# A change to a kernel

A Trainium2 kernel in raw Bass. Each change is traced through the code before it is run; then its result is given, and at the end why.

## The inputs

From the reference program:

~~~python
D_MODEL = 1024
BATCH = 1
SEQ = 256
DEPTH = 2
HEAD_DIM = 64
A_HEADS = D_MODEL // 256
B_HEADS = D_MODEL // 256
C_HEADS = D_MODEL // 128
A_WIDTH = A_HEADS * HEAD_DIM
B_WIDTH = B_HEADS * HEAD_DIM
C_WIDTH = C_HEADS * HEAD_DIM
D_MIX = A_WIDTH + B_WIDTH + C_WIDTH
CHUNK = 128
LN_EPS = 1e-5
RW_DECAY_LORA = 64
RW_A_LORA = 64
RW_GATE_LORA = 128
GN_EPS = 64e-5
C_KV_GROUPS = 2
C_Q_PER_GROUP = C_HEADS // C_KV_GROUPS
C_KV_WIDTH = C_KV_GROUPS * HEAD_DIM
CMP_BLOCK = 32
CMP_STRIDE = 16
CMP_HIDDEN = 2 * HEAD_DIM
SLC_BLOCK = 64
SLC_TOPK = 16
WINDOW = 512
Q_BLOCK = 128
NEG_INF = -1e30
FORCE = 1e4
ROPE_THETA = 500000.0
ROPE_DIM = HEAD_DIM // 4
D_FF = 2816
N_EXPERTS = 8
TOP_K = 2
PLE_DIM = 256
RMS_EPS = 1e-6
N_DENSE = (DEPTH + 1) // 2
N_MOE = DEPTH // 2
A_SIZES = (A_WIDTH, A_WIDTH)
B_SIZES = (B_WIDTH, B_WIDTH, B_WIDTH, RW_DECAY_LORA, RW_A_LORA, RW_GATE_LORA)
C_SIZES = (C_WIDTH,) + (C_KV_WIDTH,) * 6 + (3 * C_HEADS,)
A_COLS = 2 * A_WIDTH
NA_HEADS = 8
def setup_inputs(seed=0):
    out = dict(first_inputs(seed))
    for name, value in second_inputs(seed + 1).items():
        if name != "x":
            out[name + "_2"] = value
    return out
def setup_inputs(seed=0):
    import zlib
    import numpy as np
    out = dict(_drawn_inputs(seed))
    spreads = {}
    factors = {'b_gate_2': 8.0,
     'final_g_2': 7.627,
     'na_rpb_2': 12.928,
     'diff_lambda_2': 5.977,
     'diff_subln_g_2': 4.792,
     'gqa_sink_2': 8.0,
     'router_b': 3.525}
    for name, (base, spread) in spreads.items():
        noise = np.random.default_rng([zlib.crc32(name.encode()), seed]).standard_normal(out[name].shape)
        drawn = base * np.exp(spread * noise) if base else spread * noise
        out[name] = __import__('jax').numpy.asarray(drawn.astype(out[name].dtype))
    for name, factor in factors.items():
        out[name] = (out[name] * factor).astype(out[name].dtype)
    return out
~~~

## The kernel

This version passes the check below. Parts that the changes do not touch are left out, as marked.

~~~python
from contextlib import ExitStack
import math
import numpy as np
import concourse.bass as bass
from concourse import mybir
F32 = mybir.dt.float32
F32R = mybir.dt.float32r
I32 = mybir.dt.int32
ACT = mybir.ActivationFunctionType
ALU = mybir.AluOpType
AX = mybir.AxisListType
P = 128
DM = 1024
SEQ = 256
NBLK = SEQ // P
KT = DM // P
# ... lines 17 to 19 left out
CH = FT // 2
NE = 8
PLE = 256
NLAYER = 2
# ... lines 24 to 37 left out
SLAB = 2048
# ... lines 39 to 43 left out
    def __init__(self, nc, ctx, name, step=1):
        self.sem, self.base, self.step = ctx.enter_context(nc.semaphore(name)), 0, step
# ... lines 46 to 51 left out
        self.counter, self.base, self.names, self.at = counter, counter.base, list(names), 0
# ... lines 53 to 60 left out
    half, exact = 16, 8
# ... lines 62 to 124 left out
    def slab(self, n, inner):
        rows = SLAB // inner
        return self.ring[:, n % SLOTS, 0:rows * inner].rearrange("p (a b) -> p a b", b=inner)
    def loads_until(self, n):
        return sum(self.plan[m] is not None for m in range(n % SLOTS, n + 1, SLOTS))
    def arrived(self, n):
        return self.loaded[n % SLOTS].sem, 16 * self.loads_until(n)
    def load(self, sp, n, src=None):
        src = self.plan[n] if src is None else src
        sp.dma_start(self.ring[:, n % SLOTS, 0:src.shape[1]], src).then_inc(self.loaded[n % SLOTS].sem, 16)
    def stream(self, sp, name, used, stop=None):
        first, last = self.range[name]
        until = min(last + SLOTS, len(self.plan))
        if stop is not None:
            until = min(until, first + stop)
        if self.stop_at is not None:
            until = min(until, max(self.stop_at, last))
        while self.next < until:
            n = self.next
            if self.plan[n] is not None:
                if n - SLOTS >= first:
                    sp.wait_ge(*used(n - SLOTS - first))
                self.load(sp, n)
            self.next += 1
class Core:
    def __init__(self, nc, ctx, arg):
        self.nc, self.ctx, self.arg, self.count = nc, ctx, arg, 0
# ... lines 152 to 155 left out
        self.hnT = None
        self.cols1 = self.sb("cols1", [P, vec_width(VEC1)])
# ... lines 158 to 162 left out
        self.bank = [self.psum[:, 512 * i:512 * (i + 1)] for i in range(8)]
# ... lines 164 to 167 left out
        self.product, self.act_stored, self.dve_stored = sig("product"), sig("act_stored"), sig("dve_stored")
# ... lines 169 to 181 left out
        self.rope_step, self.bias_step = sig("rope_step"), sig("bias_step")
        self.scratch_io, self.moved = sig("scratch_io", 16), sig("moved", 16)
        self.ks_moved, self.kw_moved = sig("ks_moved", 16), sig("kw_moved", 16)
# ... lines 185 to 187 left out
    def tmp(self, ctx, name, shape, dt=F32):
        self.count += 1
        return ctx.enter_context(self.nc.sbuf_tensor(f"{name}_{self.count}", shape, dt))
    def new_hnT(self, ctx):
        self.hnT = self.tmp(ctx, "hnT", [P, KT, SEQ])
    def c(self, name):
        at, rows, width = CONST_AT[name]
        if at < KEPT_W:
            return self.const[0:rows, at:at + width]
        return self.const1[0:rows, at - KEPT_W:at - KEPT_W + width]
# ... lines 198 to 201 left out
    K.n_sums = n_parts
# ... lines 203 to 211 left out
VEC1 = [("g_mix", 8), ("g_ffn", 8), ("g_ple", 8), ("rw_mu", 8), ("rw_w0", 2), ("rw_a0", 2), ("rw_k_k", 2),
        ("rw_k_a", 2), ("rw_r_k", 2), ("nsa_cmp_pos", 16)]
VEC2 = [("norm_g_2", 24), ("b_gate_2", 24), ("diff_subln_g_2", 1)]
def vec_at(table, name, layer):
    at = 0
    for n, rows in table:
        if n == name:
            return NLAYER * at + layer * rows
        at += rows
    raise KeyError(name)
# ... lines 222 to 233 left out
    parts = {
        "ln": np.concatenate([over(get("gm_ln_g")), over(get("gm_ln_b"))], axis=1),
        "ws": get("gm_ws").transpose(2, 0, 1).reshape(P, RH * P),
        "lora_up": np.concatenate([get("rw_w_up"), get("rw_a_up")], axis=0),
        "g_up": get("rw_g_up"),
        "gn": np.concatenate(gn, axis=0),
# ... lines 240 to 244 left out
    return np.concatenate([parts[name] for name, _ in PARAMS], axis=1)
def row_to_all(t, offset, n, parts=P):
    return bass.AP(tensor=t.tensor, offset=offset, ap=[[0, parts], [1, n]])
def setup_stage(K, T):
    nc, arg, W = K.nc, K.arg, K.weights
# ... lines 250 to 258 left out
            sp.dma_start(K.cols1[:, :], arg["cols1"]).then_inc(K.inputs_in.sem, 16)
# ... lines 260 to 286 left out
    for dst, src in moves:
# ... lines 288 to 290 left out
    def __init__(self, K, ctx, gain_at, cols, banks, parts=None):
        self.K, self.banks, self.parts, self.n_sums = K, banks, parts, K.n_sums
# ... lines 293 to 296 left out
        at = SEQ if self.banks[kt] in self.banks[0:kt] else 0
        return self.K.bank[self.banks[kt]][:, at:at + SEQ]
    def sum(self, v):
        K = self.K
        K.nc.vector.tensor_reduce(self.stat[:, 0, :], K.sums[:, :, 0:self.n_sums], AX.X, ALU.add).then_inc(K.norm_summed.sem, 1)
    def root(self, a):
        K = self.K
# ... lines 304 to 307 left out
        K = self.K
# ... lines 309 to 311 left out
            K.nc.vector.tensor_scalar(self.diag[:, blk, :], K.c("ident"), self.stat[:, 2, blk:blk + 1], None,
                                      ALU.mult).then_inc(K.norm_diag.sem, 1)
    def turn(self, t, kt):
        K = self.K
        for k in range(kt):
            if self.banks[k] == self.banks[kt]:
                t.wait_ge(*K.norm_low(k + 1))
        for blk in range(NBLK):
            if kt == 0:
                t.wait_ge(*K.norm_diag(blk + 1))
            last = K.nc.tensor.matmul(self.out(kt)[:, blk * P:(blk + 1) * P], K.h[:, blk, kt * P:(kt + 1) * P],
                                      self.diag[:, blk, :], start=True, stop=True)
        last.then_inc(K.norm_turned.sem, 1)
    def high(self, a, kt):
        K = self.K
        a.wait_ge(*K.norm_turned(kt + 1))
        K.nc.scalar.activation(self.parts[0][:, kt, :], self.out(kt), ACT.Copy, scale=self.gain(kt)).then_inc(K.norm_high.sem, 1)
    def low(self, v, kt):
        K = self.K
        v.wait_ge(*K.norm_high(kt + 1))
        K.nc.vector.scalar_tensor_tensor(self.parts[1][:, kt, :], self.out(kt), self.gain(kt), as_f(self.parts[0][:, kt, :]),
                                         ALU.mult, ALU.subtract).then_inc(K.norm_low.sem, 1)
    def whole(self, a, kt):
        K = self.K
        a.wait_ge(*K.norm_turned(kt + 1))
        K.nc.scalar.activation(K.hnT[:, kt, :], self.out(kt), ACT.Copy, scale=self.gain(kt)).then_inc(K.norm_low.sem, 1)
    def ready(self, t, kt):
        t.wait_ge(*self.K.norm_low(kt + 1))
    def done(self):
        K = self.K
        for s, n in ((K.norm_summed, 1), (K.norm_root, 1), (K.norm_diag, NBLK), (K.norm_turned, KT), (K.norm_low, KT)):
            s.advance(n)
        if self.parts:
            K.norm_high.advance(KT)
def norm_rows_stage(K, rows, gain, at_sync):
    nc = K.nc
    ctx = ExitStack()
# ... lines 349 to 391 left out
def product3(nc, out, steps, ready=None):
    n = 3 * len(steps)
    j = 0
    for k, ((ah, al), (bh, bl)) in enumerate(steps):
        if ready:
            ready(k)
        for a, b in ((ah, bh), (ah, bl), (al, bh)):
            last = nc.tensor.matmul(out, a, b, start=(j == 0), stop=(j == n - 1))
            j += 1
    return last
class SplitSlabs:
    def __init__(self, K, ctx, name, used, slots=2, widths=None, tiles=None, places=None):
        self.K, self.used, self.widths, self.tiles = K, used, widths or {}, tiles or {}
        first, until = K.weights.range[name]
        self.places = [first + n for n in places or range(until - first)]
        self.count, self.slots = len(self.places), slots
        self.parts = [K.tmp(ctx, n, [P, slots, SLAB], F32R) for n in ("slab_high", "slab_low")]
# ... lines 409 to 417 left out
    def high(self, a, n):
        if n < self.count:
            a.wait_ge(*self.K.weights.arrived(self.places[n]))
            if n >= self.slots:
                a.wait_ge(*self.used(n - self.slots))
            for out, raw in zip(self.pieces(self.of(self.parts[0], n), n), self.pieces(self.raw(n), n)):
                self.K.nc.scalar.activation(out, raw, ACT.Copy).then_inc(self.K.split_hi.sem, 1)
    def low(self, v, n):
        if n < self.count:
            pieces = zip(*(self.pieces(t, n) for t in (self.of(self.parts[1], n), self.raw(n), self.of(self.parts[0], n))))
            for k, (out, raw, hi) in enumerate(pieces):
                v.wait_ge(self.K.split_hi.sem, self.hi + (n + KT // 2 if n else k + 1))
                self.K.nc.vector.tensor_tensor(out, raw, as_f(hi), ALU.subtract).then_inc(self.K.split_lo.sem, 1)
# ... lines 431 to 443 left out
    def split(self, n):
        return self.K.split_lo.sem, self.lo + n + KT // 2
    def ready(self, t, n):
        if n:
            t.wait_ge(*self.split(n))
            return None
        def wait(k):
            if k % 2 == 0:
                t.wait_ge(self.K.split_lo.sem, self.lo + k // 2 + 1)
        return wait
    def both(self, n):
        return [self.of(part, n) for part in self.parts]
    def done(self):
        self.K.split_hi.advance(self.count + KT // 2 - 1)
        self.K.split_lo.advance(self.count + KT // 2 - 1)
def dense_ffn_stage(K, name, weight, factor, gain_at, cols):
    nc, W = K.nc, K.weights
    first, last_slab = W.range[name]
# ... lines 462 to 466 left out
    ctx = ExitStack()
    with ctx:
        hn = hn_parts(K, ctx)
        norm = NormTurn(K, ctx, gain_at, cols, (0, 1, 2, 3, 6, 7, 0, 1), hn)
        gate, gate_sum, lift = (K.tmp(ctx, n, [P, 3, SEQ]) for n in ("gate_act", "gate_sum", "lift"))
# ... lines 472 to 474 left out
        high = K.tmp(ctx, "weight_high", [P, 2, 3, KT * P], F32R)
        low = K.tmp(ctx, "weight_low", [P, 2, 3, KT * P], F32R)
# ... lines 477 to 497 left out
        with nc.Block() as block:
# ... lines 499 to 532 left out
            def tile_down(t, i=None, opens=False, closes=False):
# ... lines 534 to 536 left out
                parts = list(enumerate(((hid_hi, hi), (hid_hi, lo), (hid_lo, hi))))
# ... lines 538 to 655 left out
        at, view = 0, {}
# ... lines 657 to 671 left out
        self.table = sb("bias_table", [32, 12])
        self.bias_rows = sb("bias_rows", [12, 512])
# ... lines 674 to 679 left out
        self.qT = sb("qT", [P, 8, SEQ])
        self.yT = sb("yT", [P, 8, SEQ])
        self.cmp_hidden = sb("cmp_hidden", [P, 2, 2 * NCMP])
        self.kcT = sb("kcT", [P, 2, SEQ])
        self.cmp_in = sb("cmp_in", [P, 2, 3, SEQ])
        self.vrows = sb("vrows", [P, 2, NBLK, P])
        self.gates = sb("gates", [P, NBLK, 24])
# ... lines 687 to 691 left out
def rope_programs(K, T, turns):
# ... lines 693 to 695 left out
    low = two_pi - hi - mid
# ... lines 697 to 706 left out
        for part in (hi, mid, low):
# ... lines 708 to 720 left out
def quad(par):
# ... lines 722 to 731 stand in the diff
    return n if n < HELD_AT else n + N_HELD
def project_stage(K, T, name, layer):
    nc, W = K.nc, K.weights
    first, _ = W.range[name]
    first_layer = layer == 0
# ... lines 737 to 744 stand in the diff
    def stored(n):
        return K.act_stored(by_act.index(n) + 1) if n in by_act else K.dve_stored(by_dve.index(n) + 1)
    def made(n):
        return K.product(job[n] + 1)
    bank_of = lambda n: K.bank[5 + job[n] % 3]
    ctx = ExitStack()
    with ctx:
        sb = lambda n, shape: K.tmp(ctx, n, shape)
        held = [K.ring_buf[:, (first + HELD_AT + n) % SLOTS, :] for n in range(N_HELD)]
        kcT = T.kcT
        hn = hn_parts(K, ctx)
        norm = NormTurn(K, ctx, vec_at(VEC1, "g_mix", layer), K.cols1, BLOCK1_NORM_BANKS, hn)
        S = SplitSlabs(K, ctx, name, used=lambda n: made(DENSE_JOBS[n]), widths={11: 24}, places=[place_of(n) for n in range(12)])
# ... lines 758 to 777 left out
        low_gate = AkT[:, :, :].rearrange("p c n -> p (c n)")
# ... lines 779 to 784 stand in the diff
        pos = vec_at(VEC1, "nsa_cmp_pos", layer)
        two = lambda bank, b=SEQ: bank[:, 0:2 * b].rearrange("p (a b) -> p a b", b=b)
# ... lines 787 to 791 left out
        ident = lambda par: K.c("ident")[quad(par), quad(par)]
# ... lines 793 to 795 left out
        bank = K.bank
# ... lines 797 to 805 left out
        dve = Steps(K.dve_step, ["low", "gate", "squares", "run", "run_prev", "clamped", "v", "inputs", ("mask", 0), "AkT",
                                 ("X", 1, 0), ("X", 1, 1), ("X", 2, 0), ("X", 2, 1), "gm_var", ("X", 3, 0), ("X", 3, 1), "RbT",
                                 "v_normed", ("X", 4, 0), ("X", 4, 1), "RkT", ("X", 5, 0), ("X", 5, 1), ("X", 6, 0), ("X", 6, 1)]
                    + [(n, c) for c in chunks for n in ("rhs", "S") if (n, c) != ("S", NRC - 1)] + ["gn_var"])
        pool = Steps(K.pool_step, [("mask", i) for i in levels] + ["shift_ready"])
        with nc.Block() as block:
            @block.sync
            def _(sp):
                def used(n):
                    return S.split(n if n < HELD_AT else n - N_HELD)
                W.stream(sp, name, used, stop=HELD_AT + 2 * N_HELD + 8)
                sp.wait_ge(*stored("kv"))
                for which in range(2):
                    for g in range(2):
                        src = kcT[g * HD:(g + 1) * HD, which, :]
# ... lines 821 to 828 stand in the diff
                    write_scratch(K, T, sp)
            @block.tensor
            def _(t):
                mm = nc.tensor.matmul
                def take_bank(n):
                    if job[n] >= 3:
                        t.wait_ge(*stored(jobs[job[n] - 3]))
                    return bank_of(n)
                def dense(n, half):
                    i = dense_at[n]
                    out, w = bank_of(n), S.both(i)
                    ready = None
# ... lines 841 to 862 stand in the diff
                    for c in chunks:
# ... lines 864 to 868 left out
                def products(n):
                    left, right, b = pairs_of[n]
# ... lines 871 to 887 left out
                def gate_rows():
                    t.wait_ge(*act("gate"))
# ... lines 890 to 895 left out
                def norms():
                    t.wait_ge(*dve("squares"))
                    mm(bank[4][:, :], K.c("per_head"), sq.rearrange("p a b -> p (a b)"), start=True, stop=True).then_inc(*pe.mark("norms"))
# ... lines 899 to 937 left out
                def mixed():
# ... lines 939 to 947 left out
                    last.then_inc(K.product.sem, 1)
                def rotate(n):
                    out, at = take_bank(n), rope_tile[n]
                    if at < 4:
# ... lines 952 to 960 stand in the diff
                        take_bank("compress")
                        t.wait_ge(*K.moved(8))
                    src = W.range[f"compress{layer}"][0] + N_HELD + which
                    if at == 0:
                        t.wait_ge(*W.arrived(src))
# ... lines 966 to 970 left out
                    if k == 7:
                        last.then_inc(K.product.sem, 1)
# ... lines 973 to 976 left out
                def chunk_rhs(c):
                    t.wait_ge(*dve(("S", c - 1)))
# ... lines 979 to 988 left out
                def chunk_out(c):
                    t.wait_ge(*act(("U", c)))
                    if c < NRC - 1:
# ... lines 992 to 996 left out
                        last.then_inc(*pe.mark(("S", c)))
# ... lines 998 to 1025 left out
                t.wait_ge(*dve("inputs"))
# ... lines 1027 to 1031 left out
                dense("q1", 0)
                level_left(1)
                t.wait_ge(*act("bonus"))
# ... lines 1035 to 1056 stand in the diff
                mixed()
                level_right(4)
                rotate("rope2")
                level_left(5)
                t.wait_ge(*dve("RkT"))
                for m in range(2 * NRC):
                    for par in PARITIES:
# ... lines 1064 to 1069 stand in the diff
                t.wait_ge(*dve(("X", NLEV, 0)))
                t.wait_ge(*dve(("X", NLEV, 1)))
# ... lines 1072 to 1086 left out
                chunk_solve(3)
# ... lines 1088 to 1095 stand in the diff
                def store(n):
                    a.wait_ge(*made(n))
                    src = bank_of(n)
                    if n in zb_tile:
                        ins = copy(T.zb[:, zb_tile[n]:zb_tile[n] + 2, 1:SEQ + 1], two(src))
                    elif n in ("u", "v"):
# ... lines 1102 to 1112 stand in the diff
                        for which in range(2):
# ... lines 1114 to 1121 left out
                def copy_rows(n):
                    _, dst, b = rows_of[n]
                    a.wait_ge(*pe(n))
                    copy(dst, bank[b][:, :].rearrange("p (c n) -> p c n", n=P)).then_inc(*act.mark(n))
                def left_parts(i):
                    for h in halves:
                        a.wait_ge(*pe(("NX", i, h)))
                        copy(NX[:, 2 * h:2 * h + 2, :], bank[h][:, 0:SEQ].rearrange("p (c n) -> p c n", n=P)).then_inc(*act.mark(("NX", i, h)))
# ... lines 1130 to 1134 left out
                a.wait_ge(*dve("low"))
                nc.scalar.activation(low, z[0:HD, 6, :], ACT.Tanh).then_inc(*act.mark("tanh"))
                a.wait_ge(*dve("gate"))
                nc.scalar.activation(gate_in, z[:, 7, :], ACT.Sigmoid).then_inc(*act.mark("gate"))
# ... lines 1139 to 1149 left out
                copy(g_rows, two(bank[2])).then_inc(*act.mark("g"))
# ... lines 1151 to 1165 left out
                copy(NT, bank[0][:, :].rearrange("p (c n) -> p c n", n=P)).then_inc(*act.mark("NT"))
                a.wait_ge(*pe("bonus"))
                copy(bonus[:, :], bank[4][:, 0:2 * NRC]).then_inc(*act.mark("bonus"))
# ... lines 1169 to 1171 left out
                S.high(a, 10)
# ... lines 1173 to 1179 stand in the diff
                left_parts(4)
                store("gates")
                left_parts(5)
                a.wait_ge(*pe("Z"))
                a.wait_ge(*stored("rope2"))
                copy(Z[:, :, :], bank[4][:, :].rearrange("p (c n) -> p c n", n=P)).then_inc(*act.mark("Z"))
                for c in chunks:
                    a.wait_ge(*pe(("U", c)))
                    copy(U[:, c % 2, :, :], bank[1][:, 0:P].rearrange("p (t d) -> p t d", d=HD)).then_inc(*act.mark(("U", c)))
# ... lines 1189 to 1211 left out
            def _(v):
# ... lines 1213 to 1218 left out
                def shift_tokens(n):
                    at = zb_tile[n]
                    v.wait_ge(*stored(n))
# ... lines 1222 to 1233 left out
                def store(n):
                    v.wait_ge(*made(n))
# ... lines 1236 to 1244 stand in the diff
                        at = rope_tile[n]
                        over = lambda table: table[:, :].unsqueeze(1).broadcast_to([P, 2, SEQ])
                        old = T.qT[:, at:at + 2, :]
# ... lines 1248 to 1261 left out
                low_part.then_inc(*dve.mark("low"))
                gate_part.then_inc(*dve.mark("gate"))
# ... lines 1264 to 1282 left out
                nc.vector.tensor_scalar(sq, two(bank[4]), 1e-24, None, ALU.max).then_inc(*dve.mark("clamped"))
                S.low(v, 5)
                shift_tokens("z2")[1].then_inc(*dve.mark("v"))
# ... lines 1286 to 1302 left out
                mult(KdT, KdT, Wi).then_inc(*dve.mark("inputs"))
# ... lines 1304 to 1317 left out
                v.wait_ge(*stored("v"))
# ... lines 1319 to 1338 left out
                L(mult(cen[:, :, :], cen[:, :, :], every(0)))
# ... lines 1340 to 1352 stand in the diff
                for c in chunks:
# ... lines 1354 to 1368 left out
                    v.wait_ge(*pe(("S", c)))
# ... lines 1370 to 1376 left out
                    last.then_inc(*dve.mark(("S", c)))
# ... lines 1378 to 1389 left out
                L(mult(all_m(Y), all_m(Y), spread(stat[:, 0, :])))
# ... lines 1391 to 1397 stand in the diff
    K.act_stored.advance(len(by_act))
    K.dve_stored.advance(len(by_dve))
    K.moved.advance(8)
# ... lines 1401 to 1403 left out
def first_steps(t, S, norm):
    for kt in range(4):
        norm.turn(t, kt)
    arrived = S.ready(t, 0)
# ... lines 1408 to 1413 left out
def add_product_stage(K, name, leftT, factor=1.0):
    nc, W = K.nc, K.weights
    first, _ = W.range[name]
    n_slabs = DM // 256
    with nc.Block() as block:
# ... lines 1419 to 1429 left out
        def _(pe):
            for n in range(n_slabs):
                pe.wait_ge(*W.arrived(first + n))
                w = W.slab(first + n, 256)
                for b in range(NBLK):
# ... lines 1435 to 1437 left out
                    last.then_inc(K.product.sem, 1)
# ... lines 1439 to 1454 left out
def nsa_stage(K, T, layer):
    nc, W = K.nc, K.weights
    name = f"w_out{layer}"
    first, _ = W.range[name]
    U, LEAD, NP, NPT = 6 * 4, 2, 3, 6
# ... lines 1460 to 1467 left out
    half = lambda t, j: t[j * HD:(j + 1) * HD]
    rows_of = lambda blk: slice(blk * P, (blk + 1) * P)
    Y = T.zb.rearrange("p a b -> p (a b)")[:, 1536:2048].rearrange("p (c n) -> p c n", n=P)
    ctx = ExitStack()
    with ctx:
# ... lines 1473 to 1509 left out
        with nc.Block() as block:
# ... lines 1511 to 1515 left out
            def _(t):
                mm = nc.tensor.matmul
# ... lines 1518 to 1525 left out
                def turn(u):
                    t.wait_ge(*nm_(u + 1))
                    if u:
                        t.wait_ge(*st(u))
                    else:
                        t.wait_ge(*act("vcmp"))
                    for j in range(2):
                        for kb in range(blocks_of(u)):
                            last = nc.tensor.transpose(turned_at(u, j, kb, turned_bank),
                                                       prob[:, u % NP, j, kb * P:min((kb + 1) * P, keys_of(u))], K.c("ident"))
                    last.then_inc(tu.sem, 1)
# ... lines 1537 to 1676 left out
        self.slab = [sig(f"expert_slab{s}", 16) for s in range(SLOTS)]
        self.placed, self.weighed, self.gathered = sig("placed"), sig("weighed"), sig("gathered")
        self.x_high, self.x_low = sig("x_high"), sig("x_low")
        self.high = [sig(f"expert_high{k}") for k in range(3)]
        self.low = [sig(f"expert_low{k}") for k in range(3)]
        self.used = [sig(f"expert_used{k}") for k in range(3)]
# ... lines 1683 to 1689 left out
    ctx = ExitStack()
    with ctx:
        rows = K.tmp(ctx, "hn_rows", [P, NBLK, DM])
# ... lines 1693 to 1699 left out
        table = K.tmp(ctx, "item_table", [1, 32], I32)
# ... lines 1701 to 1704 left out
    ctx = ExitStack()
# ... lines 1706 to 1708 left out
        lg, first, second, a = sb("logits", be), sb("first", be), sb("second", be), sb("route_tmp", be)
# ... lines 1710 to 1784 left out
def moe_experts(K, rows, slot_of, gate_of, table):
    nc, arg, W, M = K.nc, K.arg, K.weights, K.moe
    high, low, used = M.high, M.low, M.used
# ... lines 1788 to 1792 left out
    ctx = ExitStack()
    with ctx:
# ... lines 1795 to 1799 left out
        gate, hidden = sb("expert_gate", [P, 2, 256]), sb("expert_hidden", [P, 256])
# ... lines 1801 to 1807 left out
        with nc.Block() as block:
# ... lines 1809 to 1833 left out
            def _(t):
# ... lines 1835 to 1859 left out
                def turn(c, i):
                    t.wait_ge(M.hid.sem, i * CH + (c + 1))
                    for j in range(2):
                        last = nc.tensor.transpose(K.bank[4][:, j * P:(j + 1) * P], hidden[:, j * P:(j + 1) * P], K.c("ident"))
                    last.then_inc(M.turned.sem, 1)
# ... lines 1865 to 2027 left out
def ple_stage(K, T, layer, name):
    nc, W = K.nc, K.weights
    first, _ = W.range[name]
    n_slabs = DM // 256
    proj_bank = (4, 5, 0, 1)
    parts = [(0, (0, 1), 6), (1, (0, 1), 7), (2, (0, 1), 2), (3, (0,), 3), (3, (1,), 4)]
# ... lines 2034 to 2040 stand in the diff
                   + [("gate", i) for i in range(2, count)])
        act = Steps(K.act_step, [("gate", i) for i in every])
        dve = Steps(K.dve_step, [("mixed", i) for i in every])
        rows = lambda b: slice(b * SEQ, (b + 1) * SEQ)
        over = lambda blocks: slice(blocks[0] * SEQ, (blocks[-1] + 1) * SEQ)
# ... lines 2046 to 2052 stand in the diff
                    sp.dma_start(dst, src).then_inc(K.params_in.sem, 16)
            @block.tensor
            def _(t):
                def proj(n):
# ... lines 2057 to 2060 left out
                                                    w[:, kt, n * 256:(n + 1) * 256], start=(kt == 0), stop=(kt == 1))
# ... lines 2062 to 2077 stand in the diff
                proj(1)
                for kt in range(4):
                    norm.turn(t, kt)
# ... lines 2081 to 2086 left out
                t.wait_ge(*dve(("mixed", 0)))
                gates(4)
# ... lines 2089 to 2096 stand in the diff
                    nc.scalar.activation(gate[:, n, over(blocks)], K.bank[bank][:, over(blocks)], ACT.Sigmoid).then_inc(*act.mark(("gate", i)))
                def squares(i):
                    n, blocks, bank = parts[i]
                    a.wait_ge(*K.h_added(i + 1))
                    for b in blocks:
                        add_square(K, b, n, n_slabs, K.bank[bank][:, rows(b)])
# ... lines 2103 to 2108 stand in the diff
                load_sqrt(K)
                squares(count - 1)
            @block.vector
# ... lines 2112 to 2118 stand in the diff
                    nc.vector.tensor_tensor(mixed, mixed, K.bank[proj_bank[n]][:, over(blocks)], ALU.mult).then_inc(*dve.mark(("mixed", i)))
                    v.wait_ge(*dve(("mixed", i)))
# ... lines 2121 to 2126 stand in the diff
class Block2Tensors:
    def __init__(self, K, ctx):
# ... lines 2129 to 2136 left out
        parts = sb("branch_parts", [P, 2, 4, SEQ], F32R)
# ... lines 2138 to 2152 left out
N_PROJECT = 15
# ... lines 2154 to 2161 left out
PIECE_AT = [sum(PIECES_OF[:i]) for i in range(len(MIXER_JOBS) + 1)]
PIECE_OWNER = [i for i, n in enumerate(PIECES_OF) for _ in range(n)]
PIECE_SLOTS = 6
FIRST_STEP_JOB = 6
N_UNITS = 24
def mixer_stage(K, T, name, layer):
    nc, W = K.nc, K.weights
    first, _ = W.range[name]
# ... lines 2170 to 2176 left out
    NP, NPT, NS = 2, 2, 8
# ... lines 2178 to 2185 left out
    with ctx:
        sb = lambda n, shape, dt=F32: K.tmp(ctx, n, shape, dt)
        hn = hn_parts(K, ctx)
        norm = NormTurn(K, ctx, vec_at(VEC2, "norm_g_2", layer) + KT, K.cols2, NORM_BANKS, hn)
        high, low = (sb(n, [P, PIECE_SLOTS, SLAB // 2], F32R) for n in ("slab_high", "slab_low"))
        gate, half_bias = sb("branch_gate", [P, 3, 2, SEQ]), sb("half_bias", [P, 24])
# ... lines 2192 to 2204 left out
        by_act = [i for i, (kind, b, n) in enumerate(jobs) if kind == "gate" or (i < N_PROJECT and i % 2 == 0)]
        by_dve = [i for i in range(n_jobs) if i not in by_act]
        def stored(i):
            return K.act_stored(by_act.index(i) + 1) if i in by_act else K.dve_stored(by_dve.index(i) + 1)
# ... lines 2209 to 2246 left out
        with nc.Block() as block:
            @block.sync
            def _(sp):
# ... lines 2250 to 2252 left out
                used = lambda n: split_done(PIECE_AT[n + 1] - 1)
# ... lines 2254 to 2261 left out
            def _(t):
                mm = nc.tensor.matmul
                def ready(i, kt):
                    q = PIECE_AT[i] + kt // 4
                    if i == 0:
                        if kt % 2 == 0:
                            t.wait_ge(*K.split_lo(kt // 2 + 1))
                        norm.ready(t, kt)
                        if 1 <= kt <= 4:
                            norm.turn(t, kt + 3)
                    elif kt % 4 == 0:
                        t.wait_ge(*split_done(q))
                def dense(i, half):
# ... lines 2275 to 2315 left out
                def turn(u):
                    t.wait_ge(*nm_(u + 1))
                    if u:
                        t.wait_ge(*st(u))
                    for j in maps(u):
                        for kb in blocks:
                            last = nc.tensor.transpose(turned_bank[:, (2 * j + kb) * P:(2 * j + kb + 1) * P],
                                                       prob[:, u % NP, j, at(kb)], K.c("ident"))
                    last.then_inc(tu.sem, 1)
# ... lines 2325 to 2376 left out
                def split(i):
                    for q in pieces_by(i):
                        owner = PIECE_OWNER[q]
                        if q == PIECE_AT[owner]:
                            a.wait_ge(*W.arrived(first + owner))
                        if q >= PIECE_SLOTS:
                            a.wait_ge(*K.product(PIECE_OWNER[q - PIECE_SLOTS] + 1))
                        copy(high_piece(q), raw_piece(q)).then_inc(K.split_hi.sem, 1)
                def store(i):
                    if i not in by_act:
                        return
                    kind, b, c = jobs[i]
                    a.wait_ge(*K.product(i + 1))
                    if kind != "gate":
                        copy_out(i, copy).then_inc(K.act_stored.sem, 1)
                        return
                    m = 4 * b + c
                    if m >= 3:
                        a.wait_ge(*stored(JOB_AT["branch", (m - 3) // 4, (m - 3) % 4]))
                    for j in range(2):
                        col = b * KT + 2 * c + j
                        last = nc.scalar.activation(gate[:, m % 3, j, :], dense_bank(i)[:, j * SEQ:(j + 1) * SEQ], ACT.Tanh,
                                                    bias=half_bias[:, col:col + 1], scale=0.5)
                    last.then_inc(K.act_stored.sem, 1)
# ... lines 2401 to 2462 left out
            def _(v):
                L = lambda ins: link(v, K.dve_chain, ins)
                def split(i):
                    for q in pieces_by(i):
                        v.wait_ge(*K.split_hi(q + 3))
                        nc.vector.tensor_tensor(low_piece(q), raw_piece(q), as_f(high_piece(q)),
                                                ALU.subtract).then_inc(K.split_lo.sem, 1)
                def store(i):
                    if i not in by_dve:
                        return
                    kind, b, c = jobs[i]
                    v.wait_ge(*K.product(i + 1))
                    if kind != "branch":
                        copy_out(i, nc.vector.tensor_copy).then_inc(K.dve_stored.sem, 1)
                        return
                    m = 4 * b + c
                    v.wait_ge(*stored(JOB_AT["gate", b, c]))
                    out = T.mergedT[:, 2 * c:2 * c + 2, :]
                    dst = gate[:, m % 3, :, :] if b else out
                    ins = nc.vector.scalar_tensor_tensor(dst, gate[:, m % 3, :, :], 1.0, halves(dense_bank(i)), ALU.add, ALU.mult)
                    if b:
                        L(ins)
                        ins = nc.vector.tensor_tensor(out, out, dst, ALU.add)
                    ins.then_inc(K.dve_stored.sem, 1)
# ... lines 2487 to 2671 left out
def hn_parts(K, ctx):
    both = K.tmp(ctx, "hnT_parts", [P, KT, 2, SEQ], F32R)
    return both[:, :, 0, :], both[:, :, 1, :], both
def block1(K, tensors, arg):
# ... lines 2676 to 2678 left out
    for l in range(NLAYER):
# ... lines 2680 to 2682 left out
            nsa_stage(K, T, l)
# ... lines 2684 to 2694 stand in the diff
        dense_ffn_stage(K, f"ffn2{l}{j}", [by_slab(arg[n][l, j]) for n in ("ffn_w_gate_2", "ffn_w_up_2", "ffn_w_down_2")], 0.5,
                        vec_at(VEC2, "norm_g_2", l) + 2 * j * KT, K.cols2)
# ... lines 2697 to 2711 left out
def column_slabs(w):
    *lead, rows, cols = w.shape
    n = cols // 256
    t = w[..., 0:n * 256].reshape(-1, rows // P, P, n, 256).transpose(0, 3, 2, 1, 4)
    return np.ascontiguousarray(t).reshape(*lead, n, P, rows // P * 256)
# ... lines 2717 to 2724 left out
def kernel(**inputs):
# ... lines 2726 to 2728 left out
    arrays, arg = {}, {}
    for name in NAMES:
        arrays[f"in_{name}"] = np.ascontiguousarray(inputs[name])
# ... lines 2732 to 2737 stand in the diff
    both = np.stack([np.asarray(inputs[name])[0].reshape(NE, 2, KT // 2, P, CH, 256) for name in ("moe_w1", "moe_w3")], axis=5)
# ... lines 2739 to 2748 left out
    for name, a in arrays.items():
        arg[name[3:]] = nc.dram_tensor(name, a.shape, mybir.dt.from_np(a.dtype), kind="ExternalInput").ap()
    scratch = {"bias_scratch": (12, 512), "skew_scratch": (P, 12 * 512), "na_scratch": (NLAYER, 64, 3720)}
    for name, shape in scratch.items():
        arg[name] = nc.dram_tensor(name, shape, F32, kind="Internal").ap()
# ... lines 2754 to 2757 left out
~~~

## The check

Each version is built for the chip and then run in the instruction-level simulator with its race detector on. The run must end, and the outputs must be finite and agree with the reference within bounds. A version can fail by a data race, a semaphore race, a deadlock, NaN or inf, wrong values, a read of memory that it has not written, or a refusal by the build. The simulator fills memory that was never written with NaN and refuses most reads of bytes that still belong to an earlier tile. The race detector takes semaphore waits and drains, with what follows from them, as order. Queue order serves between TensorE's matmuls and transposes, except in the row-tile case below; on another engine it does not order a compute instruction's write after an earlier compute instruction's read, whatever the distance. It also counts as data races, when nothing orders them, two engines on one PSUM bank and 32-partition quadrant, reads included; two matmuls from different row tiles of one tiling mode into one bank and quadrant; and two Pool instructions in which different Q7 cores both read or both write the same 16 partitions, the cores being counted from each operand's start partition. A wait on an engine's compute instruction covers its earlier compute instructions. Most reads of SBUF or PSUM bytes last written under another tensor's name are refused, padding included.

## Change 1, to the kernel above

~~~diff
--- before.py
+++ after.py
@@ -722,10 +722,11 @@
     return slice(par * HD, (par + 1) * HD)
 PARITIES = range(2)
 NORM_BANKS = (4, 5, 6, 7, 2, 3, 4, 5)
-BLOCK1_JOBS = ["z3", "z1", "z0", "z2", "u", "v", "kv", "q0", "q1", "ks", "rope0", "kw", "rope1", "gates", "mix", "rope2", "rope3",
-               "compress"]
-DENSE_JOBS = ["z3", "z1", "z0", "z2", "u", "v", "kv", "q0", "q1", "ks", "kw", "gates"]
+BLOCK1_JOBS = ["z3", "z1", "z0", "z2", "u", "v", "kv", "q0", "q1", "keys", "rope0", "rows", "rope1", "gates", "mix", "rope2",
+               "gate_rows", "rope3", "compress"]
+DENSE_JOBS = ["z3", "z1", "z0", "z2", "u", "v", "kv", "q0", "q1", "keys", "rows", "gates"]
 DENSE_COLUMNS = [5, 3, 2, 4, 0, 1, 8, 6, 7, 9, 10, 11]
+KV_AT = 9 * 256
 HELD_AT = 6
 N_HELD = 3
 def place_of(n):
@@ -737,8 +738,8 @@
     jobs = BLOCK1_JOBS
     job = {n: i for i, n in enumerate(jobs)}
     dense_at = {n: i for i, n in enumerate(DENSE_JOBS)}
-    by_act = ["z3", "z1", "z0", "z2", "u", "v", "kv", "ks", "gates", "compress"]
-    by_dve = ["q0", "q1", "rope0", "kw", "rope1", "mix", "rope2", "rope3"]
+    by_act = ["z3", "z1", "z0", "z2", "u", "v", "kv", "keys", "gates", "compress"]
+    by_dve = ["q0", "q1", "rope0", "rows", "rope1", "mix", "rope2", "gate_rows", "rope3"]
     zb_tile = {"z0": 0, "z1": 2, "z2": 4, "z3": 6}
     q_tile = {"q0": 0, "q1": 2}
     rope_tile = {"rope0": 0, "rope1": 2, "rope2": 4, "rope3": 6}
@@ -779,6 +780,7 @@
         low, gate_in = low_gate[0:HD, 0:SEQ], low_gate[:, SEQ:2 * SEQ]
         run_prev, gn_sq = sig, NX
         turns = shift[:, 0:2, :].rearrange("p c n -> p (c n)")
+        gateT = T.kcT[0:24, 0, :]
         rotated = Z[:, :, :].rearrange("p (a b) n -> p a (b n)", a=2)
         rope_by_vector, rope_by_scalar = rope_programs(K, T, turns) if first_layer else (None, None)
         col = lambda n, j: K.cols1[:, vec_at(VEC1, n, layer) + j:vec_at(VEC1, n, layer) + j + 1]
@@ -821,8 +823,8 @@
                         sp.dma_start(T.cmp_in[0:HD, which, g, :], src).then_inc(K.moved.sem, 16)
                         sp.dma_start(T.cmp_in[HD:P, which, g, 0:SEQ - 1], src[:, 1:SEQ]).then_inc(K.moved.sem, 16)
                 W.stream(sp, name, used)
-                for n, tile, there in (("ks", 4, K.ks_moved), ("kw", 6, K.kw_moved)):
-                    sp.wait_ge(*stored(n))
+                sp.wait_ge(*stored("keys"))
+                for tile, there in ((4, K.ks_moved), (6, K.kw_moved)):
                     sp.dma_start(T.qT[0:HD, tile + 1, :], T.qT[HD:P, tile, :]).then_inc(there.sem, 16)
                     sp.dma_start(T.qT[HD:P, tile + 1, :], T.qT[0:HD, tile, :]).then_inc(there.sem, 16)
                 if first_layer:
@@ -841,22 +843,13 @@
                     if half == 0:
                         take_bank(n)
                         ready = S.ready(t, i) if i else first_steps(t, S, norm)
-                    if n in ("ks", "kw") and half == 0:
-                        parts = [(out[:, 0:SEQ], "w", slice(0, P))]
-                    elif n in ("ks", "kw"):
-                        parts = [(out[:, SEQ + b * P:SEQ + (b + 1) * P], b, slice(P, 2 * P)) for b in range(NBLK)]
-                    elif n == "v":
-                        parts = [(out[:, half * SEQ:(half + 1) * SEQ], half, slice(0, 256))]
-                    elif n == "gates":
-                        parts = [(out[:, half * 24:(half + 1) * 24], half, slice(0, 24))]
-                    else:
-                        parts = [(out[:, half * SEQ:(half + 1) * SEQ], "w", slice(half * P, (half + 1) * P))]
-                    for dst, left, cols in parts:
-                        tokens = slice(None) if left == "w" else slice(left * P, (left + 1) * P)
-                        steps = [([part[:, kt, cols] for part in w], [x[:, kt, tokens] for x in hn[0:2]]) for kt in range(KT)]
-                        last = product3(nc, dst, steps if left == "w" else [(x, y) for y, x in steps], ready)
-                        ready = None
-                    if half:
+                    by_row = n in ("v", "rows")
+                    cols = slice(0, 24) if n == "gates" else slice(0, 256) if by_row else slice(half * P, (half + 1) * P)
+                    tokens = slice(half * P, (half + 1) * P) if by_row else slice(None)
+                    dst = out[0:24, 0:SEQ] if n == "gates" else out[:, half * SEQ:(half + 1) * SEQ]
+                    steps = [([part[:, kt, cols] for part in w], [x[:, kt, tokens] for x in hn[0:2]]) for kt in range(KT)]
+                    last = product3(nc, dst, [(x, y) for y, x in steps] if by_row else steps, ready)
+                    if half or n == "gates":
                         last.then_inc(K.product.sem, 1)
                 def turn_rows(n):
                     src, _, b = rows_of[n]
@@ -952,9 +945,15 @@
                         t.wait_ge(*stored("q0" if at == 0 else "q1"))
                     else:
                         t.wait_ge(*(K.ks_moved if at == 4 else K.kw_moved)(2))
-                        t.wait_ge(*stored("ks" if at == 4 else "kw"))
+                        t.wait_ge(*stored("keys"))
                     mm(out[:, :], K.c("rotate"), T.qT[:, at:at + 2, :].rearrange("p a b -> p (a b)"),
                        start=True, stop=True).then_inc(K.product.sem, 1)
+                def turn_gates():
+                    out = take_bank("gate_rows")
+                    t.wait_ge(*stored("gates"))
+                    for b in range(NBLK):
+                        last = nc.tensor.transpose(out[:, b * 24:(b + 1) * 24], gateT[:, b * P:(b + 1) * P], K.c("ident")[0:24, 0:24])
+                    last.then_inc(K.product.sem, 1)
                 def compress_part(k):
                     which, at = divmod(k, 4)
                     if k == 0:
@@ -1035,22 +1034,21 @@
                 turn_rows("B")
                 dense("q1", 1)
                 level_right(1)
-                dense("ks", 0)
+                dense("keys", 0)
                 level_left(2)
                 t.wait_ge(*act("B"))
                 turn_rows("Kd")
-                dense("ks", 1)
+                dense("keys", 1)
                 level_right(2)
                 rotate("rope0")
-                dense("kw", 0)
+                dense("rows", 0)
                 level_left(3)
                 t.wait_ge(*act("Kd"))
                 products("RbT")
-                dense("kw", 1)
+                dense("rows", 1)
                 level_right(3)
                 rotate("rope1")
                 dense("gates", 0)
-                dense("gates", 1)
                 level_left(4)
                 t.wait_ge(*dve("RbT"))
                 products("RkT")
@@ -1064,6 +1062,7 @@
                         last = mm(bank[4][quad(par), m * HD:(m + 1) * HD], mat(AkT, m)[quad(par)], mat(V, m)[quad(par)],
                                   start=True, stop=True)
                 last.then_inc(*pe.mark("Z"))
+                turn_gates()
                 rotate("rope3")
                 level_right(5)
                 compress_part(0)
@@ -1088,8 +1087,7 @@
                 chunk_out(3)
                 compress_part(7)
                 if first_layer:
-                    t.wait_ge(*stored("rope2"))
-                    mm(bank_of("rope2")[0:12, :], T.table[:, :], K.c("bucket"), start=True, stop=True).then_inc(K.bias_step.sem, 1)
+                    mm(bank[0][0:12, :], T.table[:, :], K.c("bucket"), start=True, stop=True).then_inc(K.bias_step.sem, 1)
             @block.scalar
             def _(a):
                 copy = lambda out, src: nc.scalar.activation(out, src, ACT.Copy)
@@ -1102,11 +1100,11 @@
                         ins = nc.scalar.activation((T.uT if n == "u" else T.v)[:, :, :], two(src), ACT.Gelu_apprx_tanh)
                     elif n == "kv":
                         ins = copy(kcT[:, :, :], two(src))
-                    elif n == "ks":
-                        copy(T.qT[:, 4, :], src[:, 0:SEQ])
-                        ins = copy(T.vrows[:, 0, :, :], two(src[:, SEQ:2 * SEQ], P))
+                    elif n == "keys":
+                        ins = copy(T.qT[:, 4:8:2, :], two(src))
                     elif n == "gates":
-                        ins = nc.scalar.activation(T.gates[:, :, :], two(src, 24), ACT.Sigmoid)
+                        a.wait_ge(*K.moved(8))
+                        ins = nc.scalar.activation(gateT, src[0:24, 0:SEQ], ACT.Sigmoid)
                     else:
                         sums = src[:, 0:6 * NCMP].rearrange("p (w n) -> p w n", w=2)
                         link(a, K.act_chain, copy(by_pos[:, :], sums[:, :, 2 * NCMP]))
@@ -1173,7 +1171,7 @@
                 left_parts(2)
                 copy_rows("Kd")
                 S.high(a, 11)
-                store("ks")
+                store("keys")
                 a.wait_ge(*dve("gm_var"))
                 nc.scalar.activation(gm_stat[:, 2, :], gm_stat[:, 1, :], ACT.Sqrt).then_inc(*act.mark("gm_root"))
                 left_parts(3)
@@ -1236,9 +1234,10 @@
                     src = bank_of(n)
                     if n in q_tile:
                         ins = nc.vector.tensor_copy(T.qT[:, q_tile[n]:q_tile[n] + 2, :], two(src))
-                    elif n == "kw":
-                        nc.vector.tensor_copy(T.qT[:, 6, :], src[:, 0:SEQ])
-                        ins = nc.vector.tensor_copy(T.vrows[:, 1, :, :], two(src[:, SEQ:2 * SEQ], P))
+                    elif n == "rows":
+                        ins = nc.vector.tensor_copy(T.vrows.rearrange("p w b n -> p b w n"), src[:, :].rearrange("p (b w n) -> p b w n", b=NBLK, w=2))
+                    elif n == "gate_rows":
+                        ins = nc.vector.tensor_copy(T.gates[:, :, :], two(src, 24))
                     elif n == "mix":
                         ins = mult(T.yT[:, 0:2, :], T.uT[:, :, :], two(src))
                     else:
@@ -1340,13 +1339,14 @@
                 nc.vector.tensor_tensor(T.v[:, :, :], cen[:, :, :], every(1), ALU.add).then_inc(*dve.mark("v_normed"))
                 for h in halves:
                     inverse(3, h)
-                store("kw")
+                store("rows")
                 masked("RkT", RkT, "until").then_inc(*dve.mark("RkT"))
                 store("rope1")
                 for h in halves:
                     inverse(4, h)
                 store("mix")
                 store("rope2")
+                store("gate_rows")
                 for h in halves:
                     inverse(5, h)
                 v.wait_ge(*act("Z"))
@@ -1391,7 +1391,7 @@
                 nc.vector.tensor_tensor(Y, Y, shift[:, :, :], ALU.add)
                 if first_layer:
                     v.wait_ge(*K.bias_step(1))
-                    nc.vector.tensor_tensor(T.bias_rows[:, :], bank_of("rope2")[0:12, :], K.c("rel_mask"), ALU.add).then_inc(K.bias_step.sem, 1)
+                    nc.vector.tensor_tensor(T.bias_rows[:, :], bank[0][0:12, :], K.c("rel_mask"), ALU.add).then_inc(K.bias_step.sem, 1)
     S.done()
     norm.done()
     K.product.advance(len(jobs))
@@ -2034,7 +2034,10 @@
     count, every = len(parts), range(len(parts))
     ctx = ExitStack()
     with ctx:
-        norm = NormTurn(K, ctx, vec_at(VEC1, "g_ple", layer), K.cols1, (0, 1, 2, 3, 0, 1, 2, 3))
+        hn = hn_parts(K, ctx)
+        norm = NormTurn(K, ctx, vec_at(VEC1, "g_ple", layer), K.cols1, (0, 1, 2, 3, 0, 1, 2, 3), hn)
+        S = SplitSlabs(K, ctx, name, used=lambda n: pe(("gate", n)))
+        S.count = n_slabs
         gate = K.tmp(ctx, "ple_gate", [P, DM // 256, NBLK * SEQ])
         following = T.loads(K.arg, layer + 1) if layer + 1 < NLAYER else []
         pe = Steps(K.pe_step, [("proj", 0), ("proj", 1), ("gate", 0), ("gate", 1), ("proj", 2), ("proj", 3)]
@@ -2046,7 +2049,7 @@
         with nc.Block() as block:
             @block.sync
             def _(sp):
-                W.stream(sp, name, lambda n: pe(("gate", n if n < n_slabs - 1 else count - 1)) if n < n_slabs else pe(("proj", n_slabs - 1)))
+                W.stream(sp, name, lambda n: S.split(n) if n < n_slabs else pe(("proj", n_slabs - 1)))
                 if following:
                     sp.wait_ge(*pe(("proj", n_slabs - 1)))
                 for dst, src in following:
@@ -2062,16 +2065,15 @@
                     last.then_inc(*pe.mark(("proj", n)))
                 def gates(i):
                     n, blocks, bank = parts[i]
-                    t.wait_ge(*W.arrived(first + n))
-                    w = W.slab(first + n, 256)
+                    arrived, w = S.ready(t, n), S.both(n)
+                    def ready(kt):
+                        arrived(kt)
+                        norm.ready(t, kt)
+                        if 1 <= kt <= 4:
+                            norm.turn(t, kt + 3)
                     for b in blocks:
-                        for kt in range(KT):
-                            if n == 0 and b == 0:
-                                norm.ready(t, kt)
-                            last = nc.tensor.matmul(K.bank[bank][:, rows(b)], K.hnT[:, kt, b * P:(b + 1) * P], w[:, kt, :],
-                                                    start=(kt == 0), stop=(kt == KT - 1))
-                            if n == 0 and b == 0 and kt + 4 < KT:
-                                norm.turn(t, kt + 4)
+                        steps = [([x[:, kt, b * P:(b + 1) * P] for x in hn[0:2]], [part[:, kt, :] for part in w]) for kt in range(KT)]
+                        last = product3(nc, K.bank[bank][:, rows(b)], steps, ready if n == 0 and b == 0 else None)
                     last.then_inc(*pe.mark(("gate", i)))
                 t.wait_ge(*W.arrived(first + n_slabs))
                 proj(0)
@@ -2089,8 +2091,10 @@
             @block.scalar
             def _(a):
                 norm.root(a)
+                S.high(a, 0)
                 for kt in range(KT):
-                    norm.whole(a, kt)
+                    norm.high(a, kt)
+                S.high(a, 1)
                 def sigmoid(i):
                     n, blocks, bank = parts[i]
                     a.wait_ge(*pe(("gate", i)))
@@ -2103,6 +2107,7 @@
                 for i in every:
                     if i == count - 1:
                         squares(i - 1)
+                    S.high(a, i + 2)
                     sigmoid(i)
                     if 0 < i < count - 1:
                         squares(i - 1)
@@ -2112,7 +2117,12 @@
             def _(v):
                 norm.sum(v)
                 norm.scales(v)
+                S.low(v, 0)
+                for kt in range(KT):
+                    norm.low(v, kt)
+                S.low(v, 1)
                 for i, (n, blocks, bank) in enumerate(parts):
+                    S.low(v, i + 2)
                     v.wait_ge(*act(("gate", i)))
                     v.wait_ge(*pe(("proj", n)))
                     mixed = gate[:, n, over(blocks)]
@@ -2121,6 +2131,7 @@
                     part = K.h[:, blocks[0]:blocks[-1] + 1, n * 256:(n + 1) * 256]
                     nc.vector.tensor_tensor(part, part, mixed.rearrange("p (b c) -> p b c", c=SEQ), ALU.add).then_inc(K.h_added.sem, 1)
     norm.done()
+    S.done()
     K.h_added.advance(count)
     K.params_in.advance(len(following))
 LAMBDA_INIT = [0.8 - 0.6 * math.exp(-0.3 * l) for l in range(NLAYER)]
@@ -2684,11 +2695,11 @@
         if l == 0:
             dense_ffn_stage(K, "dense", [by_slab(arg[n][0]) for n in ("ffn_w1", "ffn_w3", "ffn_w2")], 1.0,
                             vec_at(VEC1, "g_ffn", l), K.cols1)
-        with ExitStack() as ctx:
-            K.new_hnT(ctx)
-            if l == 1:
+        if l == 1:
+            with ExitStack() as ctx:
+                K.new_hnT(ctx)
                 moe_stage(K, T, l)
-            ple_stage(K, T, l, f"ple{l}")
+        ple_stage(K, T, l, f"ple{l}")
     row_norm_stage(K, arg["g_final"], True)
 def block2(K, arg):
     def ffn(l, j):
@@ -2732,6 +2743,9 @@
     for names, lay in ((COLUMN_SLABS, column_slabs), (ROW_SLABS, row_slabs), (WHOLE_SLABS, whole_slab)):
         for name in names:
             arrays[f"in_{name}"] = lay(np.asarray(inputs[name]))
+    w_in = np.array(inputs["w_in"])
+    w_in[:, :, KV_AT + P:KV_AT + 3 * P] = w_in[:, :, KV_AT + P:KV_AT + 3 * P].reshape(NLAYER, DM, 2, P)[:, :, ::-1].reshape(NLAYER, DM, 2 * P)
+    arrays["in_w_in"] = column_slabs(w_in)
     rest = np.asarray(inputs["w_in"])[:, :, D_IN // 256 * 256:]
     arrays["in_w_in_rest"] = whole_slab(rest)
     arrays["in_moe_w2"] = arrays["in_moe_w2"].reshape(NE * CH, P, SLAB)
~~~

### Trace

1. Hunks in order.
- Job tables: `ks`/`kw` become `keys`/`rows`; `gate_rows` is inserted at index 16, giving 19 jobs.
- `by_act`/`by_dve` follow the new names; `gateT = T.kcT[0:24, 0, :]` is added.
- Sync waits once for `keys`, then does four qT moves.
- `dense` loses its special column lists; `gates` becomes one half with a [24, 256] output.
- `turn_gates` transposes gateT back to rows. The bias matmul moves to bank 0.
- The ACT and DVE stores follow.
- ple: `hn_parts`, `SplitSlabs` and `product3` replace the plain fp32 matmul; the sync `used` callback, the ACT order and the DVE order change with it.
- block1: hnT exists only for the MoE. Host: `w_in` columns are permuted.

2. Is the host permutation the one the kernel expects? C begins at 512 + 1024 = 1536 = 6·256. q fills slabs 6 and 7, and kc|vc fills slab 8. `KV_AT = 2304` therefore starts at ks, vs, kw, vw. Columns 2432:2688 are vs|kw; the reshape to (2, DM, 2, 128) with `[:, :, ::-1]` gives kw|vs. Slab 9 becomes ks|kw and slab 10 vs|vw. `np.array` copies, so `rest` at 2816 is unaffected. The layout agrees.

3. Does `dense` feed each store what it expects? `keys` half 0 puts ks in out[:, 0:256], and half 1 puts kw in 256:512; the copy to `T.qT[:, 4:8:2, :]` has shape [128, 2, 256] on both sides, tiles 4 and 6. For `rows`, half b holds tokens of block b, with vs and then vw along 256 columns. `"p (b w n) -> p b w n"` against vrows viewed as `p b w n` matches. `v` keeps its old form. `gates` uses w[:, kt, 0:24] as stationary and 256 tokens as moving, output 24 x 256, one increment at half 0; the call to `dense("gates", 1)` is gone. The counts agree.

4. Do job numbers follow PE order? keys 9, rope0 10, rows 11, rope1 12, gates 13, mix 14, rope2 15, gate_rows 16, rope3 17, compress 18. PE issues: keys, rope0, rows, rope1, gates, mixed, rope2, Z, turn_gates, rope3, compress. It is the same order. Banks are 5 + job%3: gates 6, mix 7, rope2 5, gate_rows 6, rope3 7, compress 5. `take_bank("gate_rows")` waits for stored(gates), rope3 for mix, compress for rope2. DVE stores rows, rope1, mix, rope2, gate_rows and later rope3, which is the `by_dve` order.

5. Can the gate path deadlock? DVE reaches `store("gate_rows")` before `inverse(5, h)`, so PE must reach `turn_gates` without what `inverse(5, h)` makes. PE's preceding waits shown are `dve("RkT")`, which DVE marked earlier. `level_left(5)` needs ACT's left_parts(4), placed before `store("gates")`; its body is left out, but left powers are copied by ACT alone. `level_right(5)` comes after `turn_gates`. ACT's `store("gates")` waits for `K.moved(8)`, whose DMAs depend on stored(kv) and on the first stream, which waits for earlier splits. No cycle appears in the printed lines.

6. Is kcT free for gateT? Its readers are the eight DMAs into cmp_in. `a.wait_ge(*K.moved(8))` counts all eight in full, the full increment that the Trainium skill's DMA page requires before data counts as landed. PE reads gateT after stored(gates). The compress store waits for product 19, which covers the transposes at product 17. The writes are under the tensor's own name, before the reads. The WAR pairs are closed.

7. Is the transpose legal? Input [24, 128] fp32 in SBUF, identity [24, 24], output [128, 24] at columns 0:24 and 24:48 of bank 6. Both start at partition 0, the same row tile. DVE then copies `two(src, 24)` into gates in fp32. Nothing here is refused.

8. qT tiles 6 and 7: tile 6 is now written by ACT. Both moves follow stored(keys). `rotate` for at=6 waits `kw_moved(2)` and stored(keys), and the DVE rope store waits for that product. vrows now has one writer, DVE.

9. Why did the bias matmul leave `bank_of("rope2")`? That is bank 5, and compress (18%3 = 0) now sits there too, with ACT reading it at the end. In bank 0, is there a pending reader? left_parts(5) is earlier; U is copied from bank 1, and `chunk_out(3)` waits `act(("U", 3))`, which follows DVE's rhs 3. If the rhs is in bank 0, that read is ordered. Where chunk_out(3) puts its output is left out (lines 973 to 976 and 998 to 1025), so a reader of bank 0 after it cannot be excluded, nor is one shown. The dropped stored(rope2) wait protected bank 5 only. DVE reads the new place after `bias_step(1)`.

10. ple normalization. PE turns 0..3, then `ready(1..4)` turns 4..7. turn(4) waits norm_low(1), turn(7) norm_low(4). norm.ready(4) at kt=4 needs turn 4, issued at kt=1; ready(7) needs turn 7, issued at kt=4. ACT high then DVE low per kt, linked by norm_high. Bank 0's second half is written only after low(0). No two engines meet in one bank. Gate 0 is in bank 6, and gates 2 and 3 in banks 2 and 3 follow norm_low(8).

11. ple splits. Slab 0 makes four pieces, slabs 1..3 one each: 7 increments. `S.count = n_slabs` makes done advance 4 + 4 - 1 = 7. high(2) waits gate 0 and high(3) gate 1; these use slots 0 and 1. ACT: high 0, norm highs, high 1, high 2, sigmoid 0, high 3, sigmoid 1, squares 0. DVE: low 0, norm lows, low 1, low 2, mix 0, low 3, mix 1. Gate 0 needs low 0 and the norms; gate 1 needs low 1. squares(0) needs h_added 1, which DVE gives without ACT's squares. DVE's low 3 needs ACT's high 3, before squares 0. Gate 4 waits `mixed` 0. It all advances.

12. ple stream: raw slabs are now read by ACT and DVE only. `S.split(n)` for n=0 is lo+4, n=3 is lo+7; a low follows its high through split_hi, so the reload is ordered after both reads. The projection slab still waits for proj 3. The lambda naming `pe` before its assignment is called only later.

13. ple operands: xh·wh, xh·wl, xl·wh with x [128, 128] and w [128, 256], all F32R. The second block's start flag clears bits of a finished group only. hn parts 16 KiB plus splits 32 KiB plus gate 8 KiB is less than dense_ffn's 16 KiB of parts and 48 KiB of weight splits with its further tiles, so space is not suspect. Layer 0 no longer needs hnT there.

14. Weighing: no certain fault is found. The riskiest new access is the bias matmul into bank 0, which leans on chunk_out(3)'s `act(("U", 3))` and on output banks not printed; the kcT overlay is closed by `a.wait_ge(*K.moved(8))`. A PSUM conflict in bank 0 is the leading alternative. The forecast is a pass.

Verdict before the run: it passes the check (chance of passing: 82 in 100).

### Result

The version passed the check. It also gave the right result on a Trainium2 chip.

## Why change 1 passed

A near version failed with a data race:

~~~text
RaceCondition: Single-core race (core 0)
WRITE(kcT_8) without proper synchronization with prior op READ(kcT_8) that updates moved to 16, but this WRITE only waited on moved >= 0. The prior op is SDMA packets on HWDGE queue of SP (qSPDynamicHW) engines 0,1,2,3,4,5,6,7,8,9,10,11,12,13,14,15 (#23 on engine 0).
Prior Instruction I-113 :  SP DMACopy wait:S[act_stored]>=7 out=[dt.float32@cmp_in_9_set:[[1536, 64], [1, 256]]] in=[dt.float32@kcT_8_set:[[512, 64], [1, 256]]] queue=qSPDynamicHW mode=Copy oob_is_err=True cce_op=AluOpType.bypass single_packet=False ant_dge_precooked=False  update:S[moved]+=16
[cut]
~~~

From that version to this one:

~~~diff
--- before.py
+++ after.py
@@ -1088,6 +1088,5 @@
                 compress_part(7)
                 if first_layer:
-                    t.wait_ge(*stored("rope2"))
-                    mm(bank_of("rope2")[0:12, :], T.table[:, :], K.c("bucket"), start=True, stop=True).then_inc(K.bias_step.sem, 1)
+                    mm(bank[0][0:12, :], T.table[:, :], K.c("bucket"), start=True, stop=True).then_inc(K.bias_step.sem, 1)
             @block.scalar
             def _(a):
@@ -1105,4 +1104,5 @@
                         ins = copy(T.qT[:, 4:8:2, :], two(src))
                     elif n == "gates":
+                        a.wait_ge(*K.moved(8))
                         ins = nc.scalar.activation(gateT, src[0:24, 0:SEQ], ACT.Sigmoid)
                     else:
@@ -1392,5 +1392,5 @@
                 if first_layer:
                     v.wait_ge(*K.bias_step(1))
-                    nc.vector.tensor_tensor(T.bias_rows[:, :], bank_of("rope2")[0:12, :], K.c("rel_mask"), ALU.add).then_inc(K.bias_step.sem, 1)
+                    nc.vector.tensor_tensor(T.bias_rows[:, :], bank[0][0:12, :], K.c("rel_mask"), ALU.add).then_inc(K.bias_step.sem, 1)
     S.done()
     norm.done()
~~~

The easiest break is the reuse of kcT: `gateT = T.kcT[0:24, 0, :]` puts the gate sigmoid over bytes that SP's DMAs are still copying into `cmp_in`. The two `which`/`g` loops issue 2·2·2 = 8 such DMAs after `stored("kv")`. Each adds 16 to `moved`, so `a.wait_ge(*K.moved(8))` waits for all 128.

Without that line, `store("gates")` waits for its product only, and nothing shown ties that to the DMAs' end. The near version's message shows this: a WRITE of `kcT_8` waited on `moved >= 0`. The earlier READ is I-113, the DMA that waits `act_stored>=7` (kv is seventh in `by_act`) and brings `moved` to 16. The writer is cut off, but of the differing lines only the ACT store into `gateT` touches kcT.

The deciding rule, that a DMA's data is done only when its full increment has arrived, is in the skill's DMA page; the message applies it.

The bias matmul also moved off `bank_of("rope2")`. That is bank 5, since 15%3 = 0, and compress is now in bank 5 too, since 18%3 = 0. A conflict with ACT's compress reads is likely in the near version, but its message does not name it. The passing version uses `bank[0]`.

The trace in hindsight. Step 6 decided it: it named kcT's eight readers, the full increment and the wait line. Step 5 is false in part: "PE's preceding waits shown are `dve("RkT")`". `rotate("rope2")` also waits, through `take_bank`, for `stored("rope1")`, and for `ks_moved(2)` and `stored("keys")`. DVE stores rope1 ahead of `gate_rows`, so its conclusion stands. Steps 5 and 9 lean on left-out lines: the bodies of the level functions, and the banks of `chunk_out`. The pass settles in the simulator the doubts about bank 0 and the deadlock. The chip run gave the right result.

To carry over. When a change lays a new value over a buffer whose readers are DMAs, count every DMA that reads the bytes it overwrites: a writer ordered after the full increment of all of them, by its own wait or through another engine's, is ordered after their reads. When a job list grows, recompute each `job % 3` bank for direct users of `bank_of`.
